# A change to a kernel

A Trainium2 kernel in raw Bass. Each change is traced through the code before it is run; then its result is given, and at the end why.

## The inputs

From the reference program:

~~~python
D_MODEL = 1024
BATCH = 1
SEQ = 256
DEPTH = 2
GRID_W = 64
NA_HEADS = 8
NA_HEAD_DIM = 64
NA_WIDTH = NA_HEADS * NA_HEAD_DIM
NA_KR_MAX = 8
NA_KW = 16
HY_WIDTH = 512
HY_SHORT = 3
HY_POS_BANDS = 16
HY_POS_DIM = 1 + 2 * HY_POS_BANDS
HY_FFN_HIDDEN = 64
HY_DECAY_TARGET = 1e-2
HY_FAST_PCT = 0.3
HY_SLOW_PCT = 1.5
HY_FILTER_SCALE = 0.03
N_BRANCHES = 2
IN_WIDTH = 3 * NA_WIDTH + 3 * HY_WIDTH + N_BRANCHES * D_MODEL
PEER_HEADS = 8
PEER_NKEYS = 128
PEER_N = PEER_NKEYS * PEER_NKEYS
PEER_DKEY = 256
PEER_TOPK = 16
PEER_CHUNK = 128
EPS = 1e-6
kernel_name = "hybrid_na_hyena_peer_encoder"
_drawn_inputs = setup_inputs
def setup_inputs(seed: int = 0) -> dict:
    key = jax.random.key(seed)
    ks = iter(jax.random.split(key, 32))
    def nrm(shape, scale):
        return jax.random.normal(next(ks), shape, jnp.float32) * scale
    return {
        "x": nrm((BATCH, SEQ, D_MODEL), 1.0),
        "norm1_g": 1.0 + nrm((DEPTH, D_MODEL), 0.02),
        "w_in": nrm((DEPTH, D_MODEL, IN_WIDTH), D_MODEL ** -0.5),
        "gate_b": nrm((DEPTH, N_BRANCHES, D_MODEL), 0.02),
        "na_q_g": 1.0 + nrm((DEPTH, NA_HEAD_DIM), 0.02),
        "na_k_g": 1.0 + nrm((DEPTH, NA_HEAD_DIM), 0.02),
        "na_rpb": nrm((DEPTH, NA_HEADS, 2 * NA_KR_MAX - 1, 2 * NA_KW - 1), 0.02),
        "hy_conv_w": nrm((DEPTH, HY_SHORT, 3 * HY_WIDTH), HY_SHORT ** -0.5),
        "hy_conv_b": nrm((DEPTH, 3 * HY_WIDTH), 0.02),
        "hy_w1": nrm((DEPTH, HY_POS_DIM, HY_FFN_HIDDEN), HY_POS_DIM ** -0.5),
        "hy_b1": nrm((DEPTH, HY_FFN_HIDDEN), 0.02),
        "hy_freq": 1.0 + nrm((DEPTH, HY_FFN_HIDDEN), 0.02),
        "hy_w2": nrm((DEPTH, HY_FFN_HIDDEN, HY_FFN_HIDDEN), HY_FFN_HIDDEN ** -0.5),
        "hy_b2": nrm((DEPTH, HY_FFN_HIDDEN), 0.02),
        "hy_w3": nrm((DEPTH, HY_FFN_HIDDEN, 2 * HY_WIDTH), HY_FILTER_SCALE * HY_FFN_HIDDEN ** -0.5),
        "hy_bias": nrm((DEPTH, HY_WIDTH), 1.0),
        "w_up_na": nrm((DEPTH, NA_WIDTH, D_MODEL), NA_WIDTH ** -0.5),
        "w_up_hy": nrm((DEPTH, HY_WIDTH, D_MODEL), HY_WIDTH ** -0.5),
        "w_out": nrm((DEPTH, D_MODEL, D_MODEL), D_MODEL ** -0.5),
        "norm2_g": 1.0 + nrm((DEPTH, D_MODEL), 0.02),
        "peer_wq": nrm((DEPTH, D_MODEL, PEER_HEADS * PEER_DKEY), D_MODEL ** -0.5),
        "peer_subkeys": nrm((DEPTH, PEER_HEADS, 2, PEER_NKEYS, PEER_DKEY // 2), (PEER_DKEY // 2) ** -0.5),
        "peer_u": nrm((DEPTH, PEER_N, D_MODEL), D_MODEL ** -0.5),
        "peer_v": nrm((DEPTH, PEER_N, D_MODEL), D_MODEL ** -0.5),
    }
def setup_inputs(seed=0):
    import zlib
    import numpy as np
    out = dict(_drawn_inputs(seed))
    spreads = {}
    factors = {'gate_b': 8.0,
     'na_q_g': 8.0,
     'na_k_g': 8.0,
     'na_rpb': 8.0,
     'hy_b1': 8.0,
     'hy_freq': 8.0,
     'hy_b2': 8.0,
     'norm2_g': 8.0,
     'peer_wq': 2.918,
     'peer_subkeys': 2.918,
     'peer_u': 3.248,
     'peer_v': 2.905}
    for name, (base, spread) in spreads.items():
        noise = np.random.default_rng([zlib.crc32(name.encode()), seed]).standard_normal(out[name].shape)
        drawn = base * np.exp(spread * noise) if base else spread * noise
        out[name] = __import__('jax').numpy.asarray(drawn.astype(out[name].dtype))
    for name, factor in factors.items():
        out[name] = (out[name] * factor).astype(out[name].dtype)
    return out
~~~

## The kernel

This version passes the check below. Parts that the changes do not touch are left out, as marked.

~~~python
import math
from contextlib import ExitStack
import numpy as np
import concourse.bass as bass
from concourse import mybir
from concourse.alu_op_type import AluOpType as ALU
P = 128
D = 1024
S = 256
DEPTH = 2
GRID_W = 64
ROWS = S // GRID_W
# ... lines 13 to 21 left out
NK = 128
# ... lines 23 to 26 left out
RING = 4
HT = D // 2
T_QK, T_V, T_HY, T_GATE = 0, 8, 12, 24
T_UP, T_OUT, T_WQ, T_U = 40, 48, 56, 72
T_VT = T_U + NK
TILES = T_VT + NK
GROUPS = TILES // RING
HEAD = 2
EDGE = 2
SORTED = 52
ROUTED = 60
# ... lines 38 to 41 left out
TOK = 4
PAIRS = TOK // 2
TGROUPS = S // TOK
LATE = NK - ROUTED
C_G1, C_G2, C_GB, C_QG, C_KG, C_CW, C_CB = 0, 8, 16, 32, 33, 34, 70
N_COLS = 82
QUAD = P // 4
WARM = 17
F32 = mybir.dt.float32
BF16 = mybir.dt.bfloat16
FP16 = mybir.dt.float16
F32R = mybir.dt.float32r
# ... lines 54 to 60 stand in the diff
ROUTE_BANKS = (2, 3, 5, 7)
WEIGHT_SCALE = 2.0 ** 15
TABLE_SCALE = 2.0 ** 12
EXPERT_SCALE = 2.0 ** 8
ROW_SCALE = 2.0 ** 6
PRODUCT_SCALE = ROW_SCALE * TABLE_SCALE
MAGIC = 1.5 * 2.0 ** 23
# ... lines 68 to 73 stand in the diff
    def at(self, layer, count):
        return layer * self.per_layer + count
def encoder_kernel(nc, x_in, stream, subkeys, cols, ffn_cols, w1_in, w2_in, w3_in, skip_in, rpb_in,
                   pos_in, dft_in, decay_in, spread_in, mask_in, mats_in, iota_in, out):
    ctx = ExitStack()
    with ctx:
        def sb(name, shape, dt=F32):
            return ctx.enter_context(nc.sbuf_tensor(name, shape, dt))
        def sem(name):
            return ctx.enter_context(nc.semaphore(name))
        def sig(name, per_layer):
            return Signal(sem(name), per_layer)
        arena_at = (nc.sbuf_base + 31) // 32 * 32
        arena = sb("arena", [P, NK * S])
        ring = sb("ring", [P, RING, D])
# ... lines 89 to 207 left out
        head_loaded = [sem(f"head_loaded{tile}") for tile in range(HEAD)]
        head_hi = [sem(f"head_hi{tile}") for tile in range(HEAD)]
        head_lo = [sem(f"head_lo{tile}") for tile in range(HEAD)]
# ... lines 211 to 213 left out
        x_loaded = [sem(f"x_loaded{b}") for b in range(KT // 2)]
        net_in = sig("net_in", 16 * 4)
        taps_in = sig("taps_in", 16 * 4)
        tables_in = sig("tables_in", 16 * (1 + ROWS))
        table_in = sig("table_in", 16)
        dft_hi_ready = sig("dft_hi_ready", 1)
        dft_lo_ready = sig("dft_lo_ready", 1)
        filters_hi_ready = sig("filters_hi_ready", 4)
        filters_lo_ready = sig("filters_lo_ready", 4)
        z_hi_ready = sig("z_hi_ready", TT)
        z_lo_ready = sig("z_lo_ready", TT)
# ... lines 225 to 232 stand in the diff
        x_summed = sig("x_summed", KT // 2)
        x_kept = sig("x_kept", KT // 2)
        gate_bias_ready = sem("gate_bias_ready")
        raw_hi_ready = sig("raw_hi_ready", 2 * KT)
        raw_ready = sig("raw_ready", 2 * KT)
        sq_ready = sig("sq_ready", KT // 2 + KT)
        sq_used = sig("sq_used", KT // 2 + KT - 1)
        sum_ready = sig("sum_ready", 2)
        ms_done = sig("ms_done", 2)
        root_ready = sig("root_ready", 2)
        h_made = sig("h_made", KT)
# ... lines 244 to 296 left out
        onehot_j_made = sig("onehot_j_made", TGROUPS)
        onehot_ready = sig("onehot_ready", TGROUPS)
        g_done = sig("g_done", TGROUPS)
        g_used = sig("g_used", TGROUPS)
        late_stored = sig("late_stored", LATE)
        v_sum = sig("v_sum", 1)
        early_sum = sig("early_sum", 1)
        sum_by_act = sig("sum_by_act", 3)
        sum_by_dve = sig("sum_by_dve", 1)
        delta_done = sig("delta_done", 4)
        early_turned = sig("early_turned", 0)
        act_chain = sem("act_chain")
# ... lines 309 to 322 stand in the diff
                    sp.dma_start(dst, src).then_inc(signal.sem, 16)
                def offsets(r):
                    qt, p0 = r // 2, (r % 2) * GRID_W
                    small(tables_in, bias[p0:p0 + GRID_W, qt, :, :].rearrange("c h s -> c (h s)"),
                          rpb_in[at, r, :, :, :, :].rearrange("a c h k n -> (a c) (h k n)"))
                if l:
                    sp.wait_ge(x_summed.sem, x_summed.at(l - 1, 1))
                small(net_in, w1[0:POS, :], w1_in[at].rearrange("a p n -> (a p) n"))
                small(net_in, pos[0:POS, :, :], pos_in)
                small(net_in, ffn_col[:, 0:3], ffn_cols[at].rearrange("a p n -> (a p) n"))
                small(net_in, w2, w2_in[at].rearrange("a p n -> (a p) n"))
                def taps(slot):
                    if slot == 0:
                        small(taps_in, spread, spread_in)
                    elif slot == 1:
                        small(taps_in, w3, w3_in[at].rearrange("a p b n -> (a p) b n"))
                    elif slot == 3:
# ... lines 340 to 361 stand in the diff
            def load_half(tile, half):
                columns = slice(half * HT, (half + 1) * HT)
                sp.dma_start(ring[:, tile, columns], stream[tile:tile + 1, :, columns].rearrange("a p n -> (a p) n")
                             ).then_inc((head_loaded[tile], ring_full[tile].sem)[half], 16)
            load_half(0, 0)
            load_x(0)
            load_half(1, 0)
            load_x(1)
            load_x(2)
            load_half(0, 1)
            load_x(3)
            load_half(1, 1)
            sp.dma_start(iota[:, :], iota_in).then_inc(iota_in_sbuf, 16)
            sp.dma_start(mats[:, :, :], mats_in).then_inc(mats_loaded, 16)
            load(2, 2)
            load(3, 3)
            for l in range(DEPTH):
# ... lines 379 to 385 stand in the diff
                sp.dma_start(out[:, two, tokens], xT[:, two, tokens]).then_inc(stored, 16)
            store(1, 0, slice(0, S))
            store(2, 1, slice(0, S))
            for tt in range(TT):
                for b in (2, 3):
                    store(1 + 2 * tt + b, b, slice(tt * P, (tt + 1) * P))
# ... lines 392 to 409 stand in the diff
                        "p a t -> p (a t)"), e_hi[:, n % RING, :], ALU.subtract).then_inc(e_lo_ready.sem, 1)
                with pool.Fori(0, NK // RING) as i:
                    for s in range(RING):
                        expert_low(i, s)
            for l in range(DEPTH):
                pool_layer(l)
        @block.scalar
        def _(act):
            steps = [0]
            def high_wait(l, i, tile):
                slot = ring_full[tile % RING]
                act.wait_ge(slot.sem, slot.at(l, i * 16 + 16 * (tile // RING + 1)))
                if tile >= RING:
                    act.wait_ge(tile_done.sem, tile_done.at(l, i * RING + (tile + 1 - RING)))
                elif l:
                    act.wait_ge(tile_done.sem, tile_done.at(l - 1, TILES + tile + 1 - RING))
            def high_part(l, i, tile):
                high_wait(l, i, tile)
                slot = tile % RING
                nc.scalar.activation(w_hi[:, slot, :], ring[:, slot, :], ACT.Copy, scale=TABLE_SCALE
# ... lines 430 to 437 stand in the diff
                    act.wait_ge(ring_full[tile].sem, 16)
                else:
                    act.wait_ge(head_loaded[tile], 16)
                nc.scalar.activation(w_hi[:, tile, columns], ring[:, tile, columns], ACT.Copy, scale=TABLE_SCALE
                                     ).then_inc(hi_ready.sem if half else head_hi[tile], 1)
            act.dma_start(cols_sb[:, :, :], cols).then_inc(cols_in, 16)
            def act_layer(l):
                n_split = [0]
                col = cols_sb[:, l, :]
                def split_next():
                    n = n_split[0]
                    n_split[0] += 1
                    high_part(l, 0, n)
                    scale_tile(n)
# ... lines 452 to 464 left out
                def copy_tile(tile, m, dst):
                    tile_wait(tile)
                    nc.scalar.activation(dst, bank[m % 4][:, 0:S], ACT.Copy, scale=1.0 / PRODUCT_SCALE
                                         ).then_inc(tile_copied.sem, 1)
                    split_behind(tile)
                def raw_high(n, k, src):
                    gain = (C_G1, C_G2)[n - 1]
                    nc.scalar.activation(raw_hi[n][:, k, :], src, ACT.Copy,
                                         scale=col[:, gain + k:gain + k + 1]).then_inc(raw_hi_ready.sem, 1)
# ... lines 474 to 498 left out
                    act.wait_ge(ms_done.sem, ms_done.at(l, n))
                    if n == 1:
                        nc.scalar.activation(v_rms[:, 0, :], v_ms_ps, ACT.Sqrt, bias=eps_col[:, :])
                    root(norm_tmp, ms_ps, P, root_ready.sem)
                def norm_high(n, pairs):
                    for b in pairs:
                        act.wait_ge(h_made.sem, h_made.at(l, (n - 1) * (KT // 2) + b + 1))
                        nc.scalar.activation(act_hi[:, 2 * b:2 * b + 2, :].rearrange("p a t -> p (a t)"),
                                             h_ps[b % 2][:, :], ACT.Copy).then_inc(h_hi_ready.sem, 1)
                if l:
                    sum_copy(l - 1, 0, 0)
# ... lines 510 to 520 stand in the diff
                else:
                    act.wait_ge(eps_set, 1)
                    load_table(ACT.Copy)
                    head_high(0, 0)
                    act.wait_ge(gains_ready, 1)
                    raw_high_pair(0)
                    head_high(1, 0)
                    raw_high_pair(1)
                    raw_high_pair(2)
                    head_high(0, 1)
                    raw_high_pair(3)
# ... lines 532 to 543 stand in the diff
                for m in range(8):
                    tile_wait(T_QK + m)
                    if m == 2:
                        norm_root(1)
                    nc.scalar.activation(qk_raw[:, m, :], bank[m % 4][:, 0:S], ACT.Copy, scale=1.0 / PRODUCT_SCALE)
                    nc.scalar.activation(qk_sq[:, m, :], bank[m % 4][:, 0:S], ACT.Square, scale=1.0 / PRODUCT_SCALE
                                         ).then_inc(tile_copied.sem, 1)
                    split_behind(T_QK + m)
                    if 4 <= m <= 6:
                        norm_high(1, ((0,), (1, 2), (3,))[m - 4])
                def hyena_in(n):
                    copy_tile(T_HY + n, 8 + n, u_pad[:, n, 1:S + 1])
# ... lines 556 to 566 left out
                for tt in range(TT):
                    nc.scalar.activation(v_tok[:, tt, :], bank[6 + tt][:, :], ACT.Copy,
                                         scale=v_rms[:, 2, tt:tt + 1]).then_inc(v_ready.sem, 1)
                sine(2, h2)
                act.wait_ge(table_in.sem, table_in.at(l, table_in.per_layer))
                nc.scalar.activation(dft_hi, dft[:, 0:2, :, :], ACT.Copy).then_inc(dft_hi_ready.sem, 1)
                for n in range(4):
                    hyena_in(n)
                for n in range(4):
                    act.wait_ge(filters_ready.sem, filters_ready.at(l, n + 1))
                    nc.scalar.activation(filters_hi[:, n, :], filters[:, n // TT, n % TT, :], ACT.Copy
# ... lines 578 to 580 left out
                for ri in range(2):
                    act.wait_ge(spec_done.sem, spec_done.at(l, 2 * ri + 1))
                    nc.scalar.activation(even_part[:, ri, :], bank[4 + 2 * ri][:, :], ACT.Copy
# ... lines 584 to 586 left out
                def gate(m):
                    tile_wait(T_GATE + m)
                    nc.scalar.activation(gates[:, m, :], bank[m % 4][:, 0:S], ACT.Tanh, scale=0.5 / PRODUCT_SCALE,
# ... lines 590 to 600 left out
                def keep_even(ri):
                    act.wait_ge(zf_done.sem, zf_done.at(l, 2 * ri + 1))
                    nc.scalar.activation(z_even[:, ri, :], bank[4 + 2 * ri][:, :], ACT.Copy
# ... lines 604 to 611 left out
                for h in range(NH):
                    gate(2 * h)
                    act.wait_ge(pT_done.sem, pT_done.at(l, h + 1))
                    nc.scalar.activation(probs_T[:, h % 2, :, :], bank[6][:, :].rearrange(
                        "p (k q) -> p k q", k=TT), ACT.Copy).then_inc(pT_ready.sem, 1)
# ... lines 617 to 623 left out
                    if h == NH - 2:
                        for tt in range(TT):
                            act.wait_ge(zt_done.sem, zt_done.at(l, tt + 1))
                            nc.scalar.activation(z_hi[:, tt, :], bank[4 + tt][:, :], ACT.Copy
                                                 ).then_inc(z_hi_ready.sem, 1)
                keep_even(1)
                def merged_high(m):
                    act.wait_ge(merged_sum.sem, merged_sum.at(l, m + 1))
                    dst = act_hi[:, m, :] if m < 4 else merged_hi[:, m - 4, :]
                    nc.scalar.activation(dst, bank[m % 4][:, S:2 * S], ACT.Copy, scale=1.0 / TABLE_SCALE
                                         ).then_inc(merged_hi_ready.sem, 1)
                def mixed_high(ct):
                    act.wait_ge(mixed_made.sem, mixed_made.at(l, ct + 1))
                    nc.scalar.activation(act_hi[:, 4 + ct, :].rearrange("p (t e) -> p e t", e=TT),
                                         bank[4 + ct][:, 0:S].rearrange("p (e t) -> p e t", e=TT), ACT.Copy,
                                         scale=ROW_SCALE).then_inc(mixed_hi_ready.sem, 1)
# ... lines 640 to 649 left out
                split_behind(T_OUT - 1)
                for m in range(8):
                    act.wait_ge(out_sum.sem, out_sum.at(l, m + 1))
                    raw_high(2, m, bank[4 + m % 4][:, 0:S])
                    square_one(m)
                    split_behind(T_OUT + m)
                act.dma_start(subk[:, :, :], subkeys[l:l + 1].rearrange("a p m n -> (a p) m n")
                              ).then_inc(subk_in.sem, 16)
                load_table(ACT.Sqrt)
                norm_root(2)
                for s in range(RING):
                    split_behind(T_WQ + s)
# ... lines 662 to 671 stand in the diff
                    nc.scalar.activation(s_all[:, tt, g * 512:(g + 1) * 512], bank[4 + g][:, :], ACT.Copy,
                                         scale=1.0 / PRODUCT_SCALE).then_inc(score_copied.sem, 1)
                def gelu(i, n, to=None):
                    act.wait_ge(tile_done.sem, tile_done.at(l, i * RING + (T_U + n + 1)))
                    dst = experts[:, bass.ds(i * RING + n, 1), :].rearrange("p a t -> p (a t)")
                    nc.scalar.activation(dst, bank[n % 4][:, 0:S], ACT.Gelu_apprx_tanh, scale=1.0 / PRODUCT_SCALE
                                         ).then_inc(gelu_done.sem, 1)
                def gelus(first, count):
                    with act.Fori(0, count // RING) as i:
                        for s in range(RING):
                            gelu(i, first + s)
                            high_part(l, i, T_U + first + s + RING)
                            scale_tile(T_U + first + s + RING)
                def expert_high(i, n):
                    nc.scalar.activation(e_hi[:, n % RING, :], experts[:, bass.ds(i * RING + n, 1), :].rearrange(
                        "p a t -> p (a t)"), ACT.Copy).then_inc(e_hi_ready.sem, 1)
                def late_gelu(i, n, to=fresh):
                    act.wait_ge(tile_done.sem, tile_done.at(l, i * RING + (T_U + ROUTED + n + 1)))
                    stored_before = n if to is fresh else n - 1
                    if stored_before > 0:
                        act.wait_ge(late_stored.sem, late_stored.at(l, i * RING + stored_before))
                    nc.scalar.activation(to[n % 2], bank[n % 2][:, 0:S], ACT.Gelu_apprx_tanh,
                                         scale=1.0 / PRODUCT_SCALE).then_inc(gelu_done.sem, 1)
                    high_part(l, i, T_U + ROUTED + n + RING)
                    scale_tile(T_U + ROUTED + n + RING)
                load_table(ACT.Gelu_apprx_tanh)
                gelus(0, SORTED - RING)
                load_table(ACT.Exp)
                act.wait_ge(best_ready.sem, best_ready.at(l, 1))
                nc.scalar.activation(expd[:, :, :], expd[:, :, :], ACT.Exp).then_inc(expd_ready.sem, 1)
                load_table(ACT.Gelu_apprx_tanh, 1)
                gelus(SORTED - RING, ROUTED + RING - SORTED)
                act.wait_ge(route_done.sem, route_done.at(l, 1))
                for n in range(EDGE):
                    late_gelu(0, n)
                with act.Fori(0, TGROUPS // RING) as i:
                    for s in range(RING):
                        late_gelu(i, EDGE + s)
                for n in range(LATE - EDGE, LATE):
                    if n == LATE - EDGE:
                        act.wait_ge(g_used.sem, g_used.at(l, TGROUPS))
                        for first in range(RING):
                            expert_high(0, first)
                    late_gelu(0, n, last_fresh)
                def v_parts(i, n):
                    act.wait_ge(tile_done.sem, tile_done.at(l, i * RING + (T_VT + n + 1)))
                    expert_high(i, n + RING)
                    high_part(l, i, T_VT + n + RING)
                for n in range(RING):
                    if n == 1:
                        act.wait_ge(late_stored.sem, late_stored.at(l, LATE))
                    v_parts(0, n)
                with act.Fori(0, NK // RING - 2) as i:
                    for s in range(RING):
                        v_parts(i, RING + s)
                if l + 1 < DEPTH:
                    for tile in range(HEAD):
                        high_part(l + 1, 0, tile)
            def sum_copy(l, half, tt):
                if half and l == DEPTH - 1:
                    act.wait_ge(early_sum.sem, early_sum.at(l, 1))
                elif half:
                    act.wait_ge(tile_done.sem, tile_done.at(l, TILES))
                else:
                    act.wait_ge(v_sum.sem, v_sum.at(l, 1))
                nc.scalar.activation(v_out[:, 2 * half + tt, :], bank[4 + 2 * half + tt][:, :], ACT.Copy,
                                     scale=1.0 / (EXPERT_SCALE * TABLE_SCALE)).then_inc(sum_by_act.sem, 1)
# ... lines 739 to 742 left out
            act.wait_ge(tile_done.sem, tile_done.at(DEPTH - 1, TILES))
            for j in range(2):
                nc.scalar.activation(v_out[:, 3, j * S:(j + 1) * S], bank[7][:, j * S:(j + 1) * S], ACT.Copy,
                                     scale=1.0 / (EXPERT_SCALE * TABLE_SCALE)).then_inc(sum_by_act.sem, 1)
        @block.vector
        def _(dve):
            count = [0]
            V = nc.vector
            V.memset(eps_col[:, :], EPS).then_inc(eps_set, 1)
            V.memset(w_rest[:, :], 0.0).then_inc(zeros_set, 1)
            def low_part(l, i, tile):
# ... lines 754 to 760 stand in the diff
                    dve.wait_ge(hi_ready.sem, hi_ready.at(0, tile + 1))
                else:
# ... lines 763 to 769 stand in the diff
                    count[0] += 1
                    ins.then_inc(dve_chain, 1)
                    dve.wait_ge(dve_chain, count[0])
                def refine(tmp, src, t, y, n):
                    y0 = tmp[0:n, 1, :]
                    link(V.reciprocal(y0, tmp[0:n, 0, :]))
                    link(V.scalar_tensor_tensor(t, src, EPS, y0, ALU.add, ALU.mult))
                    link(V.scalar_tensor_tensor(t, t, -0.5, y0, ALU.mult, ALU.mult))
                    return V.scalar_tensor_tensor(y, t, 1.5, y0, ALU.add, ALU.mult)
                def raw_low(n, k, src):
                    gain = (C_G1, C_G2)[n - 1]
                    V.scalar_tensor_tensor(raw_lo[n][:, k, :], src, col[:, gain + k:gain + k + 1],
                                           raw_hi[n][:, k, :], ALU.mult, ALU.subtract
# ... lines 783 to 804 left out
                def h_low(n, b):
                    dve.wait_ge(h_hi_ready.sem, h_hi_ready.at(l, (n - 1) * (KT // 2) + b + 1))
                    two = slice(2 * b, 2 * b + 2)
                    V.tensor_tensor(act_lo[:, two, :].rearrange("p a t -> p (a t)"), h_ps[b % 2][:, :],
                                    act_hi[:, two, :].rearrange("p a t -> p (a t)"),
                                    ALU.subtract).then_inc(h_ready.sem, 1)
# ... lines 811 to 823 left out
                def attention_parts(p):
                    dve.wait_ge(pv_done.sem, pv_done.at(l, p + 1))
                    link(V.tensor_scalar(attn_hi[:, p, :], attn_ps[p], 1.0 / TABLE_SCALE, None, ALU.mult))
                    V.scalar_tensor_tensor(attn_lo[:, p, :], attn_ps[p], 1.0 / TABLE_SCALE, attn_hi[:, p, :],
                                           ALU.mult, ALU.subtract).then_inc(attn_ready.sem, 1)
                def sine_argument(n, b):
# ... lines 830 to 833 left out
                    link(V.tensor_scalar(turns, turns, MAGIC, None, ALU.subtract))
# ... lines 835 to 838 left out
                def sum_copy():
                    dve.wait_ge(v_sum.sem, v_sum.at(l - 1, 1))
                    V.tensor_scalar(v_out[:, 1, :], bank[5][:, :], 1.0 / (EXPERT_SCALE * TABLE_SCALE), None, ALU.mult
# ... lines 842 to 867 left out
                    sum_copy()
                else:
                    dve.wait_ge(cols_in, 16)
                    V.tensor_scalar(cols_sb[:, :, 0:2 * KT], cols_sb[:, :, 0:2 * KT], ROW_SCALE, None, ALU.mult
                                    ).then_inc(gains_ready, 1)
                    dve.wait_ge(gains_ready, 1)
                for b0 in (0, 2):
                    for b in (b0, b0 + 1):
                        if l:
                            add_delta(b, delta[b][:, :])
                    for b in (b0, b0 + 1):
# ... lines 879 to 886 stand in the diff
                V.tensor_tensor(norm_tmp[:, 1, :], norm_tmp[:, 0, :], norm_tmp[:, 1, :], ALU.add
# ... lines 888 to 893 stand in the diff
                link(V.scalar_tensor_tensor(v_tmp_ps, v_tmp_ps, -0.5, v_rms[:, 1, :], ALU.mult, ALU.mult))
                V.scalar_tensor_tensor(v_rms[:, 2, :], v_tmp_ps, 1.5, v_rms[:, 1, :], ALU.add, ALU.mult
                                       ).then_inc(v_scale_ready.sem, 1)
                normalised(1, lambda s: None)
                def normalise_qk(n):
                    dve.wait_ge(spread_done.sem, spread_done.at(l, n + 1))
                    gain = C_QG if n < 2 else C_KG
                    V.scalar_tensor_tensor(qk_n[:, 2 * n:2 * n + 2, :].rearrange("p a t -> p (a t)"),
                                           qk_raw[:, 2 * n:2 * n + 2, :].rearrange("p a t -> p (a t)"),
                                           col[:, gain:gain + 1], bank[4 + n][:, :], ALU.mult, ALU.mult
                                           ).then_inc(qk_ready.sem, 1)
# ... lines 905 to 924 left out
                V.tensor_tensor(w3_sd[:, 1, :], w3[:, 0, :], w3[:, 1, :], ALU.subtract
# ... lines 926 to 929 left out
                V.tensor_tensor(dft_lo, dft[:, 0:2, :, :], dft_hi.bitcast(F32), ALU.subtract
# ... lines 931 to 940 left out
                for n in range(4):
                    dve.wait_ge(filters_hi_ready.sem, filters_hi_ready.at(l, n + 1))
                    V.tensor_tensor(filters_lo[:, n, :], filters[:, n // TT, n % TT, :],
                                    filters_hi[:, n, :].bitcast(F32), ALU.subtract
# ... lines 945 to 953 left out
                for ri in range(2):
# ... lines 955 to 959 left out
                    V.tensor_tensor(spectrum[:, ri, 1, :], first, second, ALU.subtract).then_inc(spec_ready.sem, 1)
# ... lines 961 to 1010 left out
                for tt in range(TT):
                    dve.wait_ge(z_hi_ready.sem, z_hi_ready.at(l, tt + 1))
                    V.tensor_tensor(z_lo[:, tt, :], bank[4 + tt][:, :], z_hi[:, tt, :].bitcast(F32), ALU.subtract
                                    ).then_inc(z_lo_ready.sem, 1)
                def mixed_halves(ri):
# ... lines 1016 to 1019 left out
                    if ri:
                        link(V.tensor_tensor(second, second, z_even[:, ri, :], ALU.subtract))
                    else:
                        link(V.tensor_tensor(second, z_even[:, ri, :], second, ALU.subtract))
# ... lines 1024 to 1028 left out
                def times_spectrum(f, re_out, im_out):
                    re, im = bank[4 + f][:, :], bank[6 + f][:, :]
                    link(V.tensor_tensor(re, im, spectrum[:, 1, f, :], ALU.mult))
                    V.tensor_tensor(re_out, prod[:, f, 0, :], re, ALU.subtract)
                    link(V.tensor_tensor(im, im, spectrum[:, 0, f, :], ALU.mult))
                    link(V.tensor_tensor(im_out, prod[:, f, 1, :], im, ALU.add))
                def fold_spectrum():
                    for ri in range(2):
                        first, second = prod[:, 0, ri, :], bank[5 + 2 * ri][:, :]
                        V.tensor_tensor(spec_y[:, ri, ri, :], first, second, ALU.add)
                        ins = V.tensor_tensor(spec_y[:, ri, 1 - ri, :], first, second, ALU.subtract)
# ... lines 1040 to 1059 left out
                def merged_low(m):
                    dve.wait_ge(merged_hi_ready.sem, merged_hi_ready.at(l, m + 1))
                    hi, lo = (act_hi, act_lo) if m < 4 else (merged_hi, merged_lo)
                    V.scalar_tensor_tensor(lo[:, m % 4, :], bank[m % 4][:, S:2 * S], 1.0 / TABLE_SCALE,
                                           hi[:, m % 4, :], ALU.mult, ALU.subtract).then_inc(up_used.sem, 1)
# ... lines 1065 to 1082 left out
                def mixed_low(ct):
                    dve.wait_ge(mixed_hi_ready.sem, mixed_hi_ready.at(l, ct + 1))
                    V.scalar_tensor_tensor(by_parity(act_lo[:, 4 + ct, :]), turned(ct), ROW_SCALE,
                                           by_parity(act_hi[:, 4 + ct, :]), ALU.mult, ALU.subtract
# ... lines 1087 to 1105 left out
                for m in range(8):
# ... lines 1107 to 1112 left out
                    elif m:
# ... lines 1114 to 1117 left out
                def scale_queries(w, s):
                    dve.wait_ge(tile_done.sem, tile_done.at(l, w * RING + (T_WQ + s + 1)))
# ... lines 1120 to 1125 left out
                with dve.Fori(2, (T_U - T_WQ) // RING) as w:
# ... lines 1127 to 1181 left out
                V.tensor_tensor(expd_v, best_v, best_v[:, :, 0:1].to_broadcast(shape), ALU.subtract
# ... lines 1183 to 1197 left out
                for tt in range(TT):
# ... lines 1199 to 1203 left out
                    link(V.tensor_tensor(rest, src[:, 2, :], slotT[:, 2, cols_], ALU.subtract))
# ... lines 1205 to 1248 left out
                    dve.wait_ge(g_used.sem, g_used.at(l, i * RING + BURST))
                    store_late(i, 1)
                    for n in range(BURST):
                        if more:
                            one_hots(i, BURST + n)
                        if n:
                            store_late(i, n + 1)
                for n in range(BURST):
                    one_hots(0, n)
                dve.wait_ge(gelu_done.sem, gelu_done.at(l, ROUTED))
                store_late(0, 0)
# ... lines 1260 to 1272 stand in the diff
            for l in range(DEPTH + 1):
                dve_layer(l)
        @block.tensor
        def _(pe):
            T = nc.tensor
            def pe_layer(l):
# ... lines 1279 to 1285 stand in the diff
                    hi, lo = parts
                    T.matmul(out_, weights(w_hi, tile, j), hi[:, k, :], start=start, stop=False,
                             skip_group_check=True)
                    T.matmul(out_, weights(w_hi, tile, j), lo[:, k, :], start=False, stop=False,
                             skip_group_check=True)
                    return T.matmul(out_, weights(w_lo, tile, j), hi[:, k, :], start=False, stop=stop,
                                    skip_group_check=True)
                def raw_parts(n):
                    return raw_hi[n], raw_lo[n]
                def contract(out_, i, tile, wait=None, parts=(act_hi, act_lo)):
                    parts_ready(i, tile)
# ... lines 1297 to 1329 left out
                def first_parts(tile, half, high):
                    if l or half:
                        (high_ready if high else parts_ready)(0, tile)
                    else:
                        pe.wait_ge((head_hi if high else head_lo)[tile], 1)
# ... lines 1335 to 1345 left out
                def first_second_halves():
# ... lines 1347 to 1351 left out
                    for tile in range(HEAD):
# ... lines 1353 to 1359 left out
                    for tile in range(HEAD):
# ... lines 1361 to 1365 left out
                    for tile in range(HEAD):
# ... lines 1367 to 1385 left out
                if l:
                    for part_rows in (first_high_rows, first_low_rows):
                        for tile in range(HEAD):
# ... lines 1389 to 1395 left out
                for m in range(HEAD, 8):
# ... lines 1397 to 1592 left out
                def query_tile(w, s, wait=None):
                    contract(bank[s % 4][:, 0:S], w, T_WQ + s, wait, (raw_hi[2], raw_lo[2])
# ... lines 1595 to 1599 left out
                with pe.Fori(1, (T_U - T_WQ) // RING) as w:
# ... lines 1601 to 1615 left out
                def u_tile(i, s, first):
                    if first + s >= 4:
                        pe.wait_ge(gelu_done.sem, gelu_done.at(l, i * RING + (first + s - 3)))
                    contract(bank[s % 4][:, 0:S], i, T_U + first + s).then_inc(tile_done.sem, 1)
                def late_tile(i, n):
                    pe.wait_ge(gelu_done.sem, gelu_done.at(l, i * RING + (ROUTED + n - (3 if n < EDGE else 1))))
                    contract(bank[n % 2][:, 0:S], i, T_U + ROUTED + n).then_inc(tile_done.sem, 1)
# ... lines 1623 to 1630 left out
                def v_tile(i, n):
# ... lines 1632 to 1634 left out
                    parts_ready(i, T_VT + n)
                    for half in range(2):
                        if first and half:
                            pe.wait_ge(late_stored.sem, late_stored.at(l, LATE - EDGE))
# ... lines 1639 to 1643 left out
                with pe.Fori(0, SORTED // RING - 1) as i:
# ... lines 1645 to 1651 left out
                with pe.Fori(0, (ROUTED - SORTED) // RING) as i:
                    for s in range(RING):
                        u_tile(i, s, SORTED)
                for n in range(EDGE):
                    late_tile(0, n)
                pe.wait_ge(gelu_done.sem, gelu_done.at(l, ROUTED))
                with pe.Fori(0, TGROUPS // RING) as i:
                    for n in range(BURST):
                        routing_weights(i, n)
                    for n in range(BURST):
                        late_tile(i, n + EDGE)
                for n in range(LATE - EDGE, LATE):
# ... lines 1664 to 1667 left out
                with pe.Fori(0, NK // RING - 2) as i:
# ... lines 1669 to 1675 left out
                v_last(l, NK - 2, 1)
            def v_half(n, half, first, last):
                slot, columns = n % RING, slice(half * HT, (half + 1) * HT)
                for tt in range(TT):
                    tokens = slice(tt * P, (tt + 1) * P)
                    for w_, e_ in ((w_hi, e_hi), (w_lo, e_hi), (w_hi, e_lo)):
                        ins = T.matmul(bank[4 + 2 * half + tt][:, :], e_[:, slot, tokens], w_[:, slot, columns],
                                       start=first and w_ is w_hi and e_ is e_hi, stop=last and e_ is e_lo,
                                       skip_group_check=True)
                    if last and half and tt == 0:
                        ins.then_inc(early_sum.sem, 1)
# ... lines 1687 to 1693 stand in the diff
                elif n == NK - 1:
                    ins.then_inc(v_sum.sem, 1)
            def turn_sums(l, half):
                both = l == DEPTH - 1
                pe.wait_ge(sum_by_act.sem, sum_by_act.at(l, 1 + (half if both else 2 * half)))
                pe.wait_ge(sum_by_dve.sem, sum_by_dve.at(l, 1 + (half if both else 0)))
                for ct in range(4):
                    for tt in range(TT):
                        at = (ct % 2) * S + tt * P
                        ins = T.transpose(delta[2 * half + ct // 2][:, at:at + P],
                                          v_out[:, 2 * half + tt, ct * P:(ct + 1) * P], identity)
                    if ct % 2:
# ... lines 1706 to 1735 left out
    half = np.stack([np.cos(theta.T), -np.sin(theta.T)])[:, 0:P].reshape(2, P, P, TT) / S
# ... lines 1737 to 1744 left out
    for half in range(2):
# ... lines 1746 to 1809 left out
~~~

## The check

Each version is built for the chip and then run in the instruction-level simulator with its race detector on. The run must end, and the outputs must be finite and agree with the reference within bounds. A version can fail by a data race, a semaphore race, a deadlock, NaN or inf, wrong values, a read of memory that it has not written, or a refusal by the build. The simulator fills memory that was never written with NaN and refuses most reads of bytes that still belong to an earlier tile.

## Change 1, to the kernel above

~~~diff
--- before.py
+++ after.py
@@ -54,7 +54,7 @@
 U32 = mybir.dt.uint32
 ACT = mybir.ActivationFunctionType
 AX = mybir.AxisListType.X
-POOL_TILES = T_VT + RING
+VECTOR_HEAD = 6
 LOWEST = -3.0e38
 WEIGHT_PARTS = 2
 BURST = RING
@@ -68,6 +68,14 @@
 TWO_PI_HI = 6.28125
 TWO_PI_LO = 2.0 * math.pi - TWO_PI_HI
 PI_BELOW = 3.1415925
+def made_by_vector(tile):
+    return tile < VECTOR_HEAD or tile >= T_VT
+def scaled_by_pool(tile):
+    return VECTOR_HEAD <= tile < T_U and tile % 2 == 1
+def lows_by_engine(tile):
+    return sum(made_by_vector(t) == made_by_vector(tile) for t in range(tile + 1))
+def scaled_by_scalar(tile):
+    return sum(not made_by_vector(t) and not scaled_by_pool(t) for t in range(tile + 1))
 class Signal:
     def __init__(self, sem, per_layer):
         self.sem, self.per_layer = sem, per_layer
@@ -225,8 +233,10 @@
         subk_in = sig("subk_in", 16)
         ring_full = [sig(f"ring_full{s}", 16 * GROUPS) for s in range(RING)]
         hi_ready = sig("hi_ready", TILES)
-        ring_scaled = sig("ring_scaled", POOL_TILES - HEAD)
-        lo_ready = sig("lo_ready", TILES)
+        ring_scaled = sig("ring_scaled", scaled_by_scalar(TILES - 1))
+        low_by_vector = sig("low_by_vector", lows_by_engine(TILES - 1))
+        low_by_pool = sig("low_by_pool", lows_by_engine(T_VT - 1))
+        pool_scaled = sem("pool_scaled")
         tile_done = sig("tile_done", TILES)
         e_hi_ready = sig("e_hi_ready", NK)
         e_lo_ready = sig("e_lo_ready", NK)
@@ -309,14 +319,21 @@
         dve_chain = sem("dve_chain")
         stored = sem("stored")
         block = ctx.enter_context(nc.Block())
+        def low_wait(eng, l, i, tile):
+            made = low_by_vector if made_by_vector(tile) else low_by_pool
+            eng.wait_ge(made.sem, made.at(l, i * RING + lows_by_engine(tile)))
         @block.sync
         def _(sp):
             def load(n, slot):
                 sp.dma_start(ring[:, slot, :], stream[bass.ds(n, 1), :, :].rearrange("a p n -> (a p) n")
                              ).then_inc(ring_full[slot].sem, 16)
-            def refill(turn, slot):
-                sp.wait_ge(lo_ready.sem, turn * RING + (slot + 1 - RING))
-                load(turn * RING + slot, slot)
+            def refill(l, i, group, slot):
+                tile = (group - 1) * RING + slot
+                if group:
+                    low_wait(sp, l, i, tile)
+                else:
+                    low_wait(sp, l - 1, i, TILES + tile)
+                load(i * RING + (l * TILES + group * RING + slot), slot)
             def layer_loads(l):
                 at = slice(l, l + 1)
                 def small(signal, dst, src):
@@ -340,22 +357,25 @@
                         small(taps_in, skip[0:1, :], skip_in[at, :])
                         small(taps_in, decay[:, :, :], decay_in)
                 for slot in range(RING):
-                    refill(l * GROUPS + 1, slot)
+                    refill(l, 0, 1, slot)
                     taps(slot)
                 for slot in range(RING):
-                    refill(l * GROUPS + 2, slot)
+                    refill(l, 0, 2, slot)
                     if slot == 0:
                         small(table_in, dft, dft_in)
                     elif slot == 2:
                         small(tables_in, mask, mask_in)
                 for r in range(ROWS):
                     for slot in (2 * (r % 2), 2 * (r % 2) + 1):
-                        refill(l * GROUPS + 3 + r // 2, slot)
+                        refill(l, 0, 3 + r // 2, slot)
                         if slot % 2 == 0:
                             offsets(r)
-                with sp.Fori(l * GROUPS + 5, (l + 1) * GROUPS) as turn:
+                with sp.Fori(0, T_VT // RING + 1 - 5) as i:
                     for slot in range(RING):
-                        refill(turn, slot)
+                        refill(l, i, 5, slot)
+                with sp.Fori(0, GROUPS - 1 - T_VT // RING) as i:
+                    for slot in range(RING):
+                        refill(l, i, T_VT // RING + 1, slot)
             def load_x(b):
                 two = slice(2 * b, 2 * b + 2)
                 sp.dma_start(xT[:, two, :], x_in[:, two, :]).then_inc(x_loaded[b], 16)
@@ -379,7 +399,7 @@
                 layer_loads(l)
                 if l + 1 < DEPTH:
                     for slot in range(RING):
-                        refill((l + 1) * GROUPS, slot)
+                        refill(l + 1, 0, 0, slot)
             def store(n, b, tokens):
                 two = slice(2 * b, 2 * b + 2)
                 sp.wait_ge(x_summed.sem, x_summed.at(DEPTH - 1, n))
@@ -392,18 +412,25 @@
             sp.wait_ge(stored, 16 * 6)
         @block.gpsimd
         def _(pool):
-            def scaled_low(l, i, tile):
+            scaled = [0]
+            def pool_low(l, i, tile):
                 slot = tile % RING
-                pool.wait_ge(ring_scaled.sem, ring_scaled.at(l, i * RING + (tile + 1 - HEAD)))
+                if scaled_by_pool(tile):
+                    pool.wait_ge(hi_ready.sem, hi_ready.at(l, tile + 1))
+                    scaled[0] += 1
+                    pool.tensor_scalar(ring[:, slot, :], ring[:, slot, :], TABLE_SCALE, None, ALU.mult
+                                       ).then_inc(pool_scaled, 1)
+                    pool.wait_ge(pool_scaled, scaled[0])
+                else:
+                    pool.wait_ge(ring_scaled.sem, ring_scaled.at(l, i * RING + scaled_by_scalar(tile)))
                 pool.tensor_tensor(w_lo[:, slot, :], ring[:, slot, :], w_hi[:, slot, :], ALU.subtract
-                                   ).then_inc(lo_ready.sem, 1)
+                                   ).then_inc(low_by_pool.sem, 1)
             def pool_layer(l):
-                pool.wait_ge(lo_ready.sem, lo_ready.at(l, HEAD))
-                for tile in range(HEAD, RING):
-                    scaled_low(l, 0, tile)
-                with pool.Fori(1, POOL_TILES // RING) as i:
+                for tile in range(VECTOR_HEAD, T_U):
+                    pool_low(l, 0, tile)
+                with pool.Fori(0, NK // RING) as i:
                     for s in range(RING):
-                        scaled_low(l, i, s)
+                        pool_low(l, i, T_U + s)
                 def expert_low(i, n):
                     pool.wait_ge(e_hi_ready.sem, e_hi_ready.at(l, i * RING + (n + 1)))
                     pool.tensor_tensor(e_lo[:, n % RING, :], experts[:, bass.ds(i * RING + n, 1), :].rearrange(
@@ -430,8 +457,9 @@
                                      ).then_inc(hi_ready.sem, 1)
             def scale_tile(tile):
                 slot = tile % RING
-                nc.scalar.activation(ring[:, slot, :], ring[:, slot, :], ACT.Copy, scale=TABLE_SCALE
-                                     ).then_inc(ring_scaled.sem, 1)
+                if not made_by_vector(tile) and not scaled_by_pool(tile):
+                    nc.scalar.activation(ring[:, slot, :], ring[:, slot, :], ACT.Copy, scale=TABLE_SCALE
+                                         ).then_inc(ring_scaled.sem, 1)
             def head_high(tile, half):
                 columns = slice(half * HT, (half + 1) * HT)
                 if half:
@@ -510,11 +538,9 @@
                     raw_high_pair(0)
                     raw_high_pair(1)
                     high_part(l, 0, 2)
-                    scale_tile(2)
                     sum_copy(l - 1, 1, 0)
                     sum_copy(l - 1, 1, 1)
                     high_part(l, 0, 3)
-                    scale_tile(3)
                     square_pair(0)
                     raw_high_pair(2)
                     raw_high_pair(3)
@@ -532,12 +558,10 @@
                     head_high(1, 1)
                     square_pair(0)
                     high_part(l, 0, 2)
-                    scale_tile(2)
                 square_pair(1)
                 square_pair(2)
                 if not l:
                     high_part(l, 0, 3)
-                    scale_tile(3)
                 square_pair(3)
                 load_table(ACT.Sqrt)
                 n_split[0] = RING
@@ -662,10 +686,9 @@
                 for s in range(RING):
                     split_behind(T_WQ + RING + s)
                     norm_high(2, (s,))
-                with act.Fori(2, (T_U - T_WQ) // RING) as w:
-                    for s in range(RING):
-                        high_part(l, w, T_WQ + s + RING)
-                        scale_tile(T_WQ + s + RING)
+                for tile in range(T_WQ + 3 * RING, T_U + RING):
+                    high_part(l, 0, tile)
+                    scale_tile(tile)
                 for n in range(8):
                     tt, g = n // 4, n % 4
                     act.wait_ge(score_done.sem, score_done.at(l, n + 1))
@@ -754,7 +777,7 @@
                 slot = tile % RING
                 dve.wait_ge(hi_ready.sem, hi_ready.at(l, i * RING + (tile + 1)))
                 V.scalar_tensor_tensor(w_lo[:, slot, :], ring[:, slot, :], TABLE_SCALE, w_hi[:, slot, :],
-                                       ALU.mult, ALU.subtract).then_inc(lo_ready.sem, 1)
+                                       ALU.mult, ALU.subtract).then_inc(low_by_vector.sem, 1)
             def head_low(tile, half):
                 columns = slice(half * HT, (half + 1) * HT)
                 if half:
@@ -763,7 +786,7 @@
                     dve.wait_ge(head_hi[tile], 1)
                 V.scalar_tensor_tensor(w_lo[:, tile, columns], ring[:, tile, columns], TABLE_SCALE,
                                        w_hi[:, tile, columns], ALU.mult, ALU.subtract
-                                       ).then_inc(lo_ready.sem if half else head_lo[tile], 1)
+                                       ).then_inc(low_by_vector.sem if half else head_lo[tile], 1)
             def dve_layer(l):
                 col = cols_sb[:, min(l, DEPTH - 1), :]
                 def link(ins):
@@ -879,8 +902,12 @@
                         raw_low_pair(b)
                         if not l:
                             head_low(b % 2, b // 2)
+                        elif b % 2:
+                            low_part(l, 0, HEAD + b // 2)
                 for b in range(KT // 2):
                     add_squares(b, pair_sum, bank[6 + b % 2][:, :])
+                    if not l and b % 2:
+                        low_part(l, 0, HEAD + b // 2)
                     if l:
                         V.tensor_copy(x_pair(b), delta[b][:, :]).then_inc(x_kept.sem, 1)
                 dve.wait_ge(sq_used.sem, sq_used.at(l, KT // 2))
@@ -888,6 +915,8 @@
                                 ).then_inc(sum_ready.sem, 1)
                 V.memset(u_pad[:, :, 0:1], 0.0)
                 V.memset(u_pad[:, :, S + 1:S + 2], 0.0)
+                for tile in range(RING, VECTOR_HEAD):
+                    low_part(l, 0, tile)
                 inverse_rms(1)
                 link(V.reciprocal(v_rms[:, 1, :], v_rms[:, 0, :]))
                 link(V.scalar_tensor_tensor(v_tmp_ps, v_ms_ps, EPS, v_rms[:, 1, :], ALU.add, ALU.mult))
@@ -1260,13 +1289,15 @@
                 with dve.Fori(0, TGROUPS // RING - 1) as i:
                     burst(i, True)
                 burst(TGROUPS // RING - 1, False)
+                low_part(l, 0, T_VT)
                 store_late(0, LATE - 3)
-                dve.wait_ge(lo_ready.sem, lo_ready.at(l, POOL_TILES))
+                low_part(l, 0, T_VT + 1)
                 for n in range(LATE - EDGE, LATE):
                     store_late(0, n, last_fresh)
-                with dve.Fori(0, (TILES - POOL_TILES) // RING) as i:
+                    low_part(l, 0, T_VT + RING + n - LATE)
+                with dve.Fori(1, NK // RING) as i:
                     for s in range(RING):
-                        low_part(l, i, POOL_TILES + s)
+                        low_part(l, i, T_VT + s)
                 if l + 1 < DEPTH:
                     for tile in range(HEAD):
                         low_part(l + 1, 0, tile)
@@ -1279,7 +1310,7 @@
                 def high_ready(i, tile):
                     pe.wait_ge(hi_ready.sem, hi_ready.at(l, i * RING + (tile + 1)))
                 def parts_ready(i, tile):
-                    pe.wait_ge(lo_ready.sem, lo_ready.at(l, i * RING + (tile + 1)))
+                    low_wait(pe, l, i, tile)
                 def weights(part_, tile, k):
                     return part_[:, tile % RING, k * P:(k + 1) * P]
                 def product(out_, tile, j, k, start, stop, parts=(act_hi, act_lo)):
@@ -1687,7 +1718,7 @@
                 return ins
             def v_last(l, n, half):
                 pe.wait_ge(e_lo_ready.sem, e_lo_ready.at(l, n + 1))
-                pe.wait_ge(lo_ready.sem, lo_ready.at(l, T_VT + n + 1))
+                low_wait(pe, l, 0, T_VT + n)
                 ins = v_half(n, half, False, n == NK - 1)
                 if half:
                     ins.then_inc(tile_done.sem, 1)
~~~

### Trace

1. Hunks in order.
 - Constants: `POOL_TILES` (204) is replaced by `VECTOR_HEAD = 6`. Four Python predicates or counts decide who makes each low part and who scales the ring slot.
 - Semaphores: `ring_scaled` gets a new per-layer total; `lo_ready` becomes `low_by_vector` and `low_by_pool`; `pool_scaled` is new.
 - SP: `refill` takes (l, i, group, slot), and the single loop becomes two.
 - GpSimd: `pool_low` may scale `ring` itself, over tiles 6 to 71 unrolled and then a loop from `T_U`.
 - ScalarE: `scale_tile` becomes conditional, four explicit calls go, and the WQ loop is unrolled.
 - VectorE: low parts are added for tiles 2 to 5 and 200 to 203, and the V loop starts at `T_VT`.
 - TensorE: waits go through `low_wait`.

2. Counts. `T_U` = 72, `T_VT` = 72 + 128 = 200, `TILES` = 328, `GROUPS` = 82. Vector makes 0..5 and 200..327: 6 + 128 = 134. Pool makes 6..199: 194. Pool scales odd tiles 7..71: 33. So `scaled_by_scalar(TILES - 1)` = 194 - 33 = 161. The per-layer total of `ring_scaled` is therefore 161, and layer 1 waits are offset by 161.

3. SP refill. Do loop bases cross from one maker to the other?
 - Group 1 waits on tiles 0..3 (vector 1..4); group 2 on tiles 4, 5 (vector 5, 6) and 6, 7 (pool 1, 2); groups 3 and 4 on tiles 8..15.
 - The first loop has 200//4 + 1 - 5 = 46 trips with base tile 16+slot. i=0 waits for pool count 11 at slot 0; i=45 reaches 196..199, the last pool tiles.
 - The second loop has 82 - 1 - 50 = 31 trips from tile 200+slot: vector count 7 first, then up to tile 323.
 - Group 0 of layer 1 waits on tiles 324..327 of layer 0, vector counts 131..134.
 Each loop stays inside one region, and `load(i * RING + (l * TILES + group * RING + slot), slot)` names the right stream tile.

4. GpSimd. Tile 6 waits for `ring_scaled` 1. Tile 7 waits for `hi_ready` 8, scales in place, waits on `pool_scaled` 1, then subtracts. The wait on its own completion is what the Trainium skill requires when a dependent read follows on an engine. ScalarE's read of slot 3 is finished by `hi_ready`, so the in-place write is ordered. Operands are SBUF only. In the loop `T_U + s`, tile 72 waits for scalar count 34, and i=31, s=3 is tile 199 with 34 + 127 = 161. These waits agree with 161 increments per layer, provided ScalarE really makes 161.

5. VectorE tiles 2 and 3. In layer 0 ScalarE runs `square_pair(0)`, `high_part(l, 0, 2)`, `square_pair(1)`, `square_pair(2)`, `high_part(l, 0, 3)`. VectorE asks for tile 2 after `add_squares` 1 and tile 3 after `add_squares` 3. No circle shows. In layer 1 tile 2 follows `raw_low_pair(1)`, and ScalarE makes its high part right after `raw_high_pair(1)`; this closes too.

6. Tiles 4 and 5 are asked for before `inverse_rms(1)`. ScalarE makes them behind tiles 0 and 1, before `norm_root(1)` at m == 2. `sum_ready` is incremented before VectorE waits for them. The body of `split_behind` and TensorE's place for the mean-square matmul are left out; the printed lines give no cycle.

7. ScalarE's scaling inside hardware loops. The new test is `if not made_by_vector(tile) and not scaled_by_pool(tile):`. It is Python, evaluated once as the body is built, on the tile argument, which holds no loop index. Question: does every loop keep to one class?
 - `gelus(0, 48)`: base 76+s, last tile 123.
 - `gelus(48, 12)`: base 124+s, last tile 135.
 - `late_gelu(0, n)` for n = 0, 1: tiles 136, 137.
 - Loop `act.Fori(0, TGROUPS // RING)`: TGROUPS = 64, so 16 trips of `late_gelu(i, EDGE + s)`. The call is `scale_tile(T_U + ROUTED + n + RING)` with n = 2+s, so base 138+s, that is 138..141.
 First trip: tiles 138..141, all scaled by ScalarE. Middle trip i=8: 170..173. Last trip i=15: 138+60 = 198, 199, 200, 201.
 The test sees 138..141 and emits the activation for all four bodies, so tiles 200 and 201 are scaled in place by ScalarE though `made_by_vector` gives them to VectorE.
 After the loop, n = 66 and 67 call `scale_tile(202)` and `scale_tile(203)`, which emit nothing. The boundary is off by `EDGE`.

8. What ScalarE and VectorE do with tile 200 (slot 0: 140 % 4 = 0, 200 % 4 = 0). ScalarE, at n = 64: Gelu; `high_part` reads ring slot 0, writes `w_hi` slot 0 and increments `hi_ready` to 201; then the activation reads and writes `ring[:, 0, :]` and increments `ring_scaled`.
 VectorE, after `burst(TGROUPS // RING - 1, False)`: `low_part(l, 0, T_VT)` waits `hi_ready.at(l, 201)` and reads `ring[:, 0, :]` in `scalar_tensor_tensor`. It has no wait on `ring_scaled`.

9. Could another wait order the two? The burst's stores at i=15 cover n = 61..64 by `store_late(i, 1)` and `store_late(i, n + 1)`; the most a Gelu wait there could demand is Gelu 64, which ScalarE issues before the high part of 200. Gelu 65 comes after the scaling, but its `store_late(0, LATE - 3)` follows `low_part(l, 0, T_VT)`. So nothing orders the scaling write against VectorE's read. Engines run independently and synchronise only through semaphores, by the Trainium skill's architecture page. Both become ready at the same increment, so overlap is the natural schedule, and the detector needs only the missing order.
 Tile 201 (slot 1) repeats it: high part to 202, then the scaling; VectorE's `low_part(l, 0, T_VT + 1)` waits for 202 alone.

10. Further consequences. Where the scaling lands before the read, the low part becomes ring · 2^12 · 2^12 - hi, far off, and the V sums are wrong. The SP refill of slot 0 waits on `low_by_vector` for 200 and may write over the slot while ScalarE still scales it. `ring_scaled` receives 163 increments per layer against 161, so layer 1 pool waits pass two early. All of these come after or together with step 9's race.

11. Remaining places. The unrolled WQ tiles 68..75 evaluate the predicate per tile, so odd ones up to 71 go to Pool and 72..75 to ScalarE: right. In the tail, ScalarE's Gelu 66 needs 65 stored; VectorE orders store 65, low 201, store 66, low 202, store 67, low 203, and each high part is made behind a Gelu whose stores already happened. No deadlock. TensorE's `parts_ready(i, T_VT + n)` starts at vector count 7 and stays in one region.

12. Weighing. The counts, refill loops and head order hold. The fault is the static predicate in `late_gelu`'s hardware loop, which still scales tiles 200 and 201 while VectorE reads the same ring slots behind `hi_ready` only. It is unordered on every schedule and is met in layer 0, before the wrong sums or the early layer 1 waits. The forecast is a data race on `ring` between ScalarE and VectorE.

Verdict before the run: it fails with a data race (chance of passing: 3 in 100).

### Result

The version failed with a data race.

~~~text
RaceCondition: Single-core race (core 0)
READ(ring) without proper synchronization with prior op WRITE(ring) which is Activation instruction #643, but this READ is only synchronized with Activation instructions through #642.
Prior Instruction I-1700 : ACT Activation out=[dt.float32@ring_set:[[4096, 128], [1, 1024]]] in=[dt.float32@ring_set:[[4096, 128], [1, 1024]], 0, 4096, 0] func=ActivationFunctionType.Copy  update:S[ring_scaled]++1
Current Instruction I-4187 : DVE TensorScalarPtr wait:S[hi_ready]>=201 out=[dt.float16@w_lo_set:[[4096, 128], [1, 1024]]] in=[dt.float32@ring_set:[[4096, 128], [1, 1024]], 4096, dt.float16@w_hi_set:[[4096, 128], [1, 1024]]] op0=AluOpType.mult reverse0=False op1=AluOpType.subtract reverse1=False apply_transpose=False is_tensor_scalar_addr=False is_scalar_tensor_tensor=True is_tensor_tensor_scan=False negate_second_output=False  update:S[low_by_vector]++1
~~~

## Trying a fix

Step 7 of the trace found this fault. Activation #643 is the `ring` scaling for tile 200, at i=15, s=2 of the `late_gelu` loop; `w_lo`'s producer waits only for `hi_ready` 201. Peeling that last trip lets `scale_tile` see tiles 198 to 201 individually.

~~~diff
--- before.py
+++ after.py
@@ -728,7 +728,9 @@
                 for n in range(EDGE):
                     late_gelu(0, n)
-                with act.Fori(0, TGROUPS // RING) as i:
+                with act.Fori(0, TGROUPS // RING - 1) as i:
                     for s in range(RING):
                         late_gelu(i, EDGE + s)
+                for n in range(TGROUPS - EDGE, LATE - EDGE):
+                    late_gelu(0, n)
                 for n in range(LATE - EDGE, LATE):
                     if n == LATE - EDGE:
~~~

Fifteen trips cover n = 2 to 61; the unrolled bodies cover 62 to 65 with the same waits and buffer parity. Tiles 198 and 199 are still scaled, 200 and 201 are not, so `ring_scaled` gets 161 per layer and VectorE reads untouched slots. The slot refills are then ordered too. The remaining risk is a second fault in the left-out code, such as the early tiles 4 and 5 or the changed low-part order. That risk is moderate. Chance of passing: 82 in 100.

The patched version passed the check.

The pass confirms that peeling the last trip leaves no write to the slots of tiles 200 and 201 unordered with VectorE's low parts of them, within the simulator; the patched version was not run on a chip. The patch cures the fault by leaving out the surplus scalings. It adds no wait and keeps every part of the change; it only adds four unrolled bodies. The worry about left-out code did not materialise.

## Why change 1 failed

The deciding rule comes from the code. `scale_tile` tests `made_by_vector(tile)` in Python when a body is built, and the loop index never enters that test, so one answer serves all trips.

In the kernel before the change Pool made tiles 2 to 203 and waited on `ring_scaled`. VectorE made only tiles 0 and 1 and those from 204, whose ring slots nobody scaled.

A chip would be harmed (not run): by the Trainium skill's architecture page engines synchronise only through semaphores, so the low part could scale a slot that ScalarE has already scaled.

The trace in hindsight. Step 7 decided it by running the loop to 198..201 against the build-time test; steps 8 and 9 found the missing order.

Step 4 is too wide in "what the Trainium skill requires when a dependent read follows on an engine": for Pool, its GPSIMD page asks this of a read of partitions that a different core wrote, and here both operations cover the same partitions. The wait itself orders the subtraction after the scaling.

Step 1's "the V loop starts at `T_VT`" gives only the base: the loop begins at i=1, so its first tile is 204. Step 9's "Both become ready at the same increment" holds only for VectorE's read: the message shows no wait on the scaling, which merely follows the high part in ScalarE's queue. The missing order stands.

Recounted and right: 134, 194, 33, 161, 46 and 31 trips, 163 increments. Step 10's two surplus increments, double scaling and early refill go with the same repair.

Step 6 rested on the left-out `split_behind`, and step 9 on the left-out `store_late`. The patched version's pass settles the first doubt and the race message the second, for the simulator only.

To carry over. When a change makes a helper choose by a Python test on a tile number, add the hardware loop's largest offset to that number and check that every trip stays in the class seen at build time.
